# A change to a kernel

A Trainium2 kernel in raw Bass. Each change is traced through the code before it is run; then its result is given, and at the end why.

## The inputs

From the reference program:

~~~python
D_MODEL = 1024
BATCH = 1
SEQ = 256
DEPTH = 2
D_FF = 2816
DN_ALPHA = (2.0 * DEPTH) ** 0.25
DN_BETA = (8.0 * DEPTH) ** -0.25
LN_EPS = 1e-5
N_MOD = 9
RG_WIDTH = D_MODEL
RG_BLOCKS = 16
RG_BLOCK = RG_WIDTH // RG_BLOCKS
CONV_W = 4
RG_C = 8.0
GLA_HEADS = 4
GLA_DK = (D_MODEL // 2) // GLA_HEADS
GLA_DV = D_MODEL // GLA_HEADS
GLA_RANK = 16
GLA_TAU = 16.0
GLA_CHUNK = 64
EVEN_SPLITS = (RG_WIDTH, RG_WIDTH, GLA_HEADS * GLA_DK, GLA_HEADS * GLA_DK,
               GLA_HEADS * GLA_DV, GLA_HEADS * GLA_DV, GLA_RANK)
EVEN_OFFSETS = tuple(int(o) for o in np.cumsum(EVEN_SPLITS)[:-1])
EVEN_IN = sum(EVEN_SPLITS)
EVEN_MIX = RG_WIDTH + GLA_HEADS * GLA_DV
MLA_HEADS = 8
MLA_NOPE = 128
MLA_ROPE = 64
MLA_V = 128
MLA_Q_RANK = 256
MLA_KV_RANK = 128
MLA_QBLOCK = 128
ROPE_THETA = 10000.0
ODD_IN = MLA_Q_RANK + MLA_KV_RANK + MLA_ROPE
N_EVEN = (DEPTH + 1) // 2
N_ODD = DEPTH // 2
F32 = jnp.float32
N_HEADS = 8
KV_HEADS = 2
GROUP = N_HEADS // KV_HEADS
HEAD_DIM = 64
def setup_inputs(seed=0):
    out = dict(first_inputs(seed))
    for name, value in second_inputs(seed + 1).items():
        if name != "x":
            out[name + "_2"] = value
    return out
def setup_inputs(seed=0):
    import zlib
    import numpy as np
    out = dict(_drawn_inputs(seed))
    spreads = {}
    factors = {'mod_b': 5.397,
     'conv_b': 8.0,
     'rg_ba': 8.0,
     'rg_bx': 8.0,
     'gla_wa2': 3.506,
     'gla_ba': 8.0,
     'gla_norm_g': 8.0,
     'q_norm_g': 8.0,
     'kv_norm_g': 8.0,
     'rel_bias_2': 8.0,
     'norm_ffn1_2': 5.476,
     'norm_mix_2': 6.219,
     'q_norm_2': 8.0,
     'k_norm_2': 8.0,
     'sink_2': 8.0,
     'conv_b_2': 12.871,
     'conv_ln_g_2': 19.174,
     'conv_ln_b_2': 26.691,
     'norm_ffn2_2': 6.118,
     'norm_pe_2': 200.0}
    for name, (base, spread) in spreads.items():
        noise = np.random.default_rng([zlib.crc32(name.encode()), seed]).standard_normal(out[name].shape)
        drawn = base * np.exp(spread * noise) if base else spread * noise
        out[name] = __import__('jax').numpy.asarray(drawn.astype(out[name].dtype))
    for name, factor in factors.items():
        out[name] = (out[name] * factor).astype(out[name].dtype)
    return out
~~~

## The kernel

This version passes the check below. Parts that the changes do not touch are left out, as marked.

~~~python
import math
from contextlib import ExitStack
import numpy as np
import concourse.bass as bass
from concourse import mybir
# ... lines 6 to 11 stand in the diff
P = 128
T = 256
D = 1024
DM = D // P
DFF = 2816
DEPTH = 2
PAIRS = DFF // T
FFN_A = 2 * PAIRS
FFN_B = DFF // (2 * P)
BLK = 2048
RAW = 4
AHEAD = 2
START = 4
NVEC = DEPTH * 9
MODK = (NVEC - 2) * DM
MODRING = 4
MODSLOT = 16
RING_AT = 16512
HANK_AT = RING_AT + 4 * (2 * RAW * BLK + 3 * DM * T + 4 * PAIRS * T + 44 * T)
HANK_N = 8 * 384
MODS_AT = (0, 48, 72, 120, 128)
GATE_AT = (0, 2, 3, 5)
LATE = (0, 3)
ALPHA = (2.0 * DEPTH) ** 0.25
HEADS_G, DK, DV = 4, 128, 256
CHUNK = 64
TAU = 16.0
KVSLOT = (0, 2, 1)
TAPS = 31
PAD = TAPS // 2
MLA_SCALE = 192.0 ** -0.5
NEG = -1e30
NEG_INF = -1e9
EVEN_A = 4 + 1 + 2 + 2 + 4 + 4 + 4
EVEN_B = 8
ODD_A = 3
ODD_M = 3
ODD_B = 4
WIN_A = 2 + 1 + 1 + 4 + 8
LAYER2 = 2 * (FFN_A + FFN_B) + WIN_A + 2 + 2 + 4 + 4 + 1
NBLK = START + 4 * (FFN_A + FFN_B) + EVEN_A + EVEN_B + ODD_A + ODD_M + ODD_B + DEPTH * LAYER2
TAP_PLAN = {1: ((0, 0, 3), (0, 3, 3)), 2: ((0, 6, 3), (0, 9, 4)), 3: ((0, 13, 3), (0, 16, 4)),
            4: ((0, 20, 3), (0, 23, 4)), 5: ((0, 27, 4), (1, 0, 3)), 6: ((1, 3, 3), (1, 6, 4)),
            7: ((1, 10, 3), (1, 13, 4)), 8: ((1, 17, 3), (1, 20, 4)), 9: ((1, 24, 2), (1, 26, 2)),
            10: ((1, 28, 2), (1, 30, 1))}
PARAMS = [("c", 8), ("mod_b", NVEC * 8), ("ln_g", 48), ("ln_b", 48), ("chunkmask", 128), ("conv_w", 32), ("conv_b", 8),
          ("rg_ba", 8), ("rg_bx", 8), ("rg_lam", 8), ("gla_ba", 4), ("gla_norm_g", 2),
          ("q_norm_g", 2), ("kv_norm_g", 1), ("norms2", 64), ("q_norm_2", 2), ("k_norm_2", 2),
          ("sink_2", 16), ("conv_w_2", 2 * TAPS * 4), ("conv_b_2", 8), ("conv_ln_g_2", 8),
          ("conv_ln_b_2", 8), ("freq", 1), ("sign", 1), ("eps5", 1), ("eps5x4", 1), ("eps6", 1), ("eps_conv", 1), ("one", 1),
          ("ident", 128), ("flip", 128), ("meanones", 128), ("headones", 128)]
X_UPDATES = 4 + 2 * 4 * 4
AT = {}
NPAR = 0
for _name, _n in PARAMS:
    AT[_name] = (NPAR, _n)
    NPAR += _n
def build(nc, xT, xn, lnrows, gaterows, stream, start, mods, params, wbd, wa2, pT, pos, masks, onehot, rb, toep, outT):
    with ExitStack() as ctx:
# ... lines 71 to 74 left out
        def sem(name):
            return ctx.enter_context(nc.semaphore(name))
# ... lines 77 to 82 left out
        h_hi = sb("h_hi", [P, 2 * PAIRS, T], F32R)
# ... lines 84 to 93 left out
        par = sb("par", [P, NPAR])
        cin = sb("cin", [P, 8])
        cact = sb("cact", [P, 8])
        modc = sb("modc", [P, 48])
        gcol = sb("gcol", [P, 8])
        bcol = sb("bcol", [P, 8])
        rstd = sb("rstd", [P, 2, T])
        small = sb("small", [P, 64])
        posi = sc[:, 0, :].bitcast(I32)
        causal = sc[:, 42:44, :].rearrange("p a n -> p (a n)")
        wa2s = sc[0:16, 40:42, :].rearrange("p a n -> p (a n)")
        zas = sc[0:16, 42, :]
        scanmask = rstd[:, 1, :]
        rbs = sb("rbs", [33, 8])
        def col(name, i=0, n=1):
            return par[:, AT[name][0] + i:AT[name][0] + i + n]
        ident = col("ident", 0, 128)
        meanones = col("meanones", 0, 128)
        def turned(k):
            return sc[:, 32 + 2 * (k % 2):34 + 2 * (k % 2), :].rearrange("p a n -> p (a n)")
        cpad = sc[:, 23:28, :].rearrange("p a n -> p (a n)")[:, 0:4 * (T + 2 * PAD)]\
            .rearrange("p (c n) -> p c n", c=4)
        acc = ps("acc", [P, 4, 512])
        ab = ps("ab", [P, 2, 512])
        mb = ps("mb", [P, 2, 512])
        acc8 = acc[:].rearrange("p b (m t) -> p (b m) t", m=2)
        def v2(bank):
            return bank.rearrange("p (m t) -> p m t", m=2)
        xt = x[:].rearrange("p m t -> p (m t)").rearrange("p (t d) -> p t d", t=2)
        nt5 = sc[:, 0:8, :].rearrange("p m t -> p (m t)").rearrange("p (t d) -> p t d", t=2)
        stats = rstd[:, 0, 0:24].rearrange("p (k s) -> p k s", k=4)
        mv = rstd[:, 0, 24:28].rearrange("p (t s) -> p t s", t=2)
        tstd, trs, tnm, spare = rstd[:, 0, 28:30], rstd[:, 0, 30:32], rstd[:, 0, 32:34], rstd[:, 0, 34:35]
        def gate_of(n):
            return 1 if n in (1, 4) else 0
        def normed(n):
            return nt5 if n == 5 else xt
        gla_q = mb[:].rearrange("p b (m t) -> p (b m) t", m=2)
        gla_k = acc8[:, 4:8, :]
        gla_v = sc[:, 16:24, :].rearrange("p (t a) n -> p t (a n)", t=2)
        qdec, kinv, cums = sc[:, 32:36, :], sc[:, 36:40, :], sc[:, 40:44, :]
        kend = cums
        gla_s = kinv
        gla_o = sc[:, 8:16, :]
        def o_bank(h):
            return mb[:, h, :] if h < 2 else ab[:, h - 2, :]
        raw_ready = [sem(f"raw_ready{i}") for i in range(RAW)]
        hi_ready = sem("hi_ready")
        lo_ready = sem("lo_ready")
        blk_done = sem("blk_done")
        bank_evac = [sem("bank_evac0"), sem("bank_evac1")]
        prod_ready = sem("prod_ready")
        hhi_ready = sem("hhi_ready")
        h_ready = sem("h_ready")
        acc_done = sem("acc_done")
        params_in = sem("params_in")
        x_in = sem("x_in")
        c_in = sem("c_in")
# ... lines 152 to 157 stand in the diff
        mod_done = sem("mod_done")
        modcol_ready = sem("modcol_ready")
        modrow_ps = sem("modrow_ps")
        modrow_taken = sem("modrow_taken")
        gate_in = [sem("gate_in0"), sem("gate_in1")]
        ln_in = sem("ln_in")
        late_in = sem("late_in")
        tvar_ready = sem("tvar_ready")
        tstd_ready = sem("tstd_ready")
        trs_ready = sem("trs_ready")
        n0_ready = sem("n0_ready")
        n1_ready = sem("n1_ready")
        turned_ps = sem("turned_ps")
        ua_ready = sem("ua_ready")
        ud_ready = sem("ud_ready")
        affine_done = sem("affine_done")
        sq_ready = sem("sq_ready")
        sqsum_ready = sem("sqsum_ready")
        var_ready = sem("var_ready")
        std_ready = sem("std_ready")
        uhi_ready = sem("uhi_ready")
        u_ready = sem("u_ready")
        x_ready = sem("x_ready")
        rinv_ready = sem("rinv_ready")
        silu_ready = sem("silu_ready")
        g2_ready = sem("g2_ready")
        rcol_ps = sem("rcol_ps")
        rcol_ready = sem("rcol_ready")
        scaled = sem("scaled")
        csig_ready = sem("csig_ready")
        act_chain = sem("act_chain")
        dve_chain = sem("dve_chain")
        pool_chain = sem("pool_chain")
        small_in = sem("small_in")
        wbd_in = sem("wbd_in")
        lam_e = sem("lam_e")
        lam_ready = sem("lam_ready")
        gates_ps = sem("gates_ps")
        gates_evac = sem("gates_evac")
        p_ready = sem("p_ready")
        sqrtp_ready = sem("sqrtp_ready")
        onep_ready = sem("onep_ready")
        sqrtp_used = sem("sqrtp_used")
        kend_ready = sem("kend_ready")
        gz_ps = sem("gz_ps")
        gz_abs = sem("gz_abs")
        ln_ready = sem("ln_ready")
        gz_min = sem("gz_min")
        cum_ready = sem("cum_ready")
        decays_ready = sem("decays_ready")
        qk_ready = sem("qk_ready")
        sct_ps = sem("sct_ps")
        ket_ps = sem("ket_ps")
        sct_ready = sem("sct_ready")
        ket_ready = sem("ket_ready")
        kv_ps = sem("kv_ps")
        state_ready = sem("state_ready")
        o_ps = sem("o_ps")
# ... lines 216 to 249 left out
        bias_v = sem("bias_v")
        bias_v_ps = sem("bias_v_ps")
        bias_out = sem("bias_out")
        hank_in = sem("hank_in")
        hankhi_ready = sem("hankhi_ready")
        hanklo_ready = sem("hanklo_ready")
        oneh_in = sem("oneh_in")
        wsq_ready = sem("wsq_ready")
        wvar_ps = sem("wvar_ps")
        wln_ready = sem("wln_ready")
        wstd_ready = sem("wstd_ready")
        wqk_ready = sem("wqk_ready")
        tap_done = sem("tap_done")
        conv_ready = sem("conv_ready")
        csum_ready = sem("csum_ready")
        cmean_ps = sem("cmean_ps")
        czc_ready = sem("czc_ready")
        csq_ready = sem("csq_ready")
        cvar_ps = sem("cvar_ps")
        cstd_ready = sem("cstd_ready")
        cn2_ready = sem("cn2_ready")
        csilu_ready = sem("csilu_ready")
        chi_ready = sem("chi_ready")
        clo_ready = sem("clo_ready")
        sig_ready = sem("sig_ready")
        m1_ready = sem("m1_ready")
        comb_ready = sem("comb_ready")
        combhi_ready = sem("combhi_ready")
        comblo_ready = sem("comblo_ready")
        p_in = sem("p_in")
        phi_ready = sem("phi_ready")
        plo_ready = sem("plo_ready")
        out_done = sem("out_done")
        block = ctx.enter_context(nc.Block())
        def at(n, it, per=RAW):
            return n if it is None else it * per + n
        plan = []
        for l in range(DEPTH):
            plan += [("ffn", 2 * l), ("even" if l % 2 == 0 else "odd", l), ("ffn", 2 * l + 1)]
        Z, UF = 0, 8
        @block.sync
        def _(sp):
            for g in range(RAW):
                sp.dma_start(raw[:, g, :], stream[g]).then_inc(raw_ready[g], 16)
            for g in range(RAW, RAW + START):
                sp.wait_ge(lo_ready, g - RAW + 1)
                sp.dma_start(raw[:, g % RAW, :], stream[g]).then_inc(raw_ready[g % RAW], 16)
            with sp.Fori(0, NBLK // RAW - 2) as it:
                for j in range(RAW):
                    sp.wait_ge(blk_done, at(j + 1, it))
                    sp.dma_start(raw[:, j, :], stream[bass.ds(at(2 * RAW + j, it), 1)].rearrange("a p n -> p (a n)"))\
                        .then_inc(raw_ready[j], 16)
            for g in range(NBLK // RAW * RAW, NBLK):
                sp.wait_ge(blk_done, g - START - RAW + 1)
                sp.dma_start(raw[:, g % RAW, :], stream[g]).then_inc(raw_ready[g % RAW], 16)
            for q in range(4):
                sp.wait_ge(x_ready, X_UPDATES - 3 + q)
                sp.dma_start(outT[:, 2 * q:2 * q + 2, :], x[:, 2 * q:2 * q + 2, :]).then_inc(out_done, 16)
# ... lines 308 to 313 stand in the diff
                    pool.wait_ge(mod_done, i - MODRING + 1)
                pool.dma_start(modmem[:, i % MODRING, :], mods[i]).then_inc(mod_in[i % MODRING], 16)
            pool.wait_ge(bias_v, 1)
            pool.dma_start(toep, sc[0:8, 34:36, :].rearrange("p a n -> p (a n)")).then_inc(bias_out, 16)
            pool.wait_ge(bias_out, 16)
            pool.wait_ge(mod_done, MODK)
            pool.wait_ge(x_ready, 4)
            for h in range(8):
                pool.dma_start(hank[:, h, :], bass.AP(toep.tensor, h * 512, [[1, P], [1, 384]]))\
                    .then_inc(hank_in, 16)
            n = [0]
            def ffn(i):
                pool.wait_ge(rinv_ready, i + 1)
                r = rstd[:, 0, :].unsqueeze(1).broadcast_to([P, 2, T])
                with pool.Fori(0, PAIRS) as it:
                    pool.wait_ge(silu_ready, at(n[0] + 1, it, 1))
                    nc.gpsimd.tensor_tensor(gated, gated, r, ALU.mult).then_inc(g2_ready, 1)
                n[0] += PAIRS
            for l in range(DEPTH):
                ffn(4 * l)
                ffn(4 * l + 2)
        @block.scalar
        def _(act):
            g = [START]
            a = [0]
            links = [0]
            ph = [0]
            cnt = {"norm": 0, "var": 0, "uf": 0, "x": 0, "h": 0}
            def link(ins):
                links[0] += 1
                ins.then_inc(act_chain, 1)
                act.wait_ge(act_chain, links[0])
            def split_hi(n, it=None):
                if n >= NBLK:
                    return
                act.wait_ge(raw_ready[n % RAW], at(16 * (n // RAW + 1), it, 16))
                nc.scalar.activation(whi[:, n % RAW, :], raw[:, n % RAW, :], ACT.Copy).then_inc(hi_ready, 1)
            def done(n, it=None):
                act.wait_ge(blk_done, at(n - START + 1, it))
            def evac(func, out, in_, **kw):
                done(g[0])
                split_hi(g[0] + AHEAD)
                nc.scalar.activation(out, in_, func, **kw).then_inc(bank_evac[a[0] % 2], 1)
                a[0] += 1
                g[0] += 1
            def pass_by(n=1):
                for _ in range(n):
                    done(g[0])
                    split_hi(g[0] + AHEAD)
                    g[0] += 1
            def skip():
                a[0] += 1
                split_hi(g[0] + AHEAD)
                g[0] += 1
            def ffn_pair(n, k, j, it):
                b = (a[0] + 2 * k) % 2
                done(n + 2 * k, it)
                split_hi(n + 2 * k + AHEAD, it)
# ... lines 372 to 375 left out
                nc.scalar.activation(h_hi[:, o, :], prod, ACT.Copy).then_inc(hhi_ready, 1)
# ... lines 377 to 426 left out
            def norm1(n):
                nc.scalar.activation(spare, col("one"), ACT.Sqrt)
# ... lines 429 to 479 left out
            def ffn2_pair(n, k, j, it):
# ... lines 481 to 487 left out
                nc.scalar.activation(h_hi[:, o, :], prod, ACT.Copy).then_inc(hhi_ready, 1)
            def gate_blocks(func, n):
                for i in range(n):
# ... lines 491 to 497 left out
                    nc.scalar.activation(h_hi[:, o:o + 2, :], prod, ACT.Copy).then_inc(hhi_ready, 1)
                    a[0] += 1
                    g[0] += 1
            def even():
# ... lines 502 to 507 left out
                nc.scalar.activation(small[:, 16:24], small[:, 8:16], ACT.Ln, bias=col("one")).then_inc(lam_e, 1)
# ... lines 509 to 523 left out
                nc.scalar.activation(sc[:, 8:16, :], sc[:, 32:40, :], ACT.Identity, bias=col("one")).then_inc(onep_ready, 1)
# ... lines 525 to 534 left out
                nc.scalar.activation(kinv, kinv, ACT.Ln, bias=col("one")).then_inc(ln_ready, 1)
# ... lines 536 to 551 left out
                nc.scalar.activation(sc[:, 40:44, :].rearrange("p a n -> p (a n)"),
                                     acc[:, 0:2, :].rearrange("p a n -> p (a n)"), ACT.Copy).then_inc(ket_ready, 1)
# ... lines 554 to 573 left out
            def attend(n, i, scale, sinks):
# ... lines 575 to 597 left out
                if 1 <= i <= 8:
# ... lines 599 to 603 left out
                    nc.scalar.activation(turned(k)[:, 0:w], acc[:, k % 2, 0:w], ACT.Copy).then_inc(pt_ready, 1)
                if 2 <= i <= 9:
                    h = i - 2
                    k = n + h
                    if causal_:
                        act.wait_ge(pv_ps, k + 1)
                        nc.scalar.activation(h_hi[:, h, :], ab[:, k % 2, 0:T], ACT.Copy).then_inc(ohi_ready, 1)
                    elif h % 2:
                        act.wait_ge(pv_ps, k + 1)
                        nc.scalar.activation(h_hi[:, h // 2, :], acc[:, 2 + (k // 2) % 2, 0:T], ACT.Copy)\
                            .then_inc(ohi_ready, 1)
            def odd():
# ... lines 616 to 635 left out
                nc.scalar.activation(h_hi[:, 16:18, :], sc[:, 37:39, :], ACT.Copy).then_inc(cnhi_ready, 1)
# ... lines 637 to 646 left out
                nc.scalar.activation(h_hi[:, 18, :], sc[:, 39, :], ACT.Copy).then_inc(cnhi_ready, 1)
# ... lines 648 to 653 left out
                for q in range(4):
                    part(up_ps, 0, q)
                    nc.scalar.activation(sc[:, 2 * q:2 * q + 2, :], v2(acc[:, q, :]), ACT.Copy).then_inc(nope_evac, 1)
# ... lines 657 to 661 left out
                for j, q in enumerate((0, 2, 1, 3)):
                    act.wait_ge(kn_ps, j + 1)
                    nc.scalar.activation(sc[:, 8 + 2 * q:10 + 2 * q, :], v2(acc[:, q, :]), ACT.Copy).then_inc(kn_evac, 1)
                split_hi(g[0] + AHEAD)
                for j, q in enumerate((0, 2, 1, 3)):
                    part(v_ps, 0, j)
                    nc.scalar.activation(sc[:, 16 + 2 * q:18 + 2 * q, :], v2(acc[:, q, :]), ACT.Copy).then_inc(v_evac, 1)
# ... lines 669 to 674 left out
            def window(l):
# ... lines 676 to 693 left out
                for j in range(12):
                    split_hi(g[0] + AHEAD)
                    if j == 0:
                        act.wait_ge(wvar_ps, l + 1)
                        for i in range(3):
                            bank = [mb[:, 0, :], mb[:, 1, :], acc[:, 0, :]][i]
                            ins = nc.scalar.activation(sc[:, 32 + 2 * i:34 + 2 * i, :], v2(bank), ACT.Ln,
# ... lines 701 to 722 left out
                nc.scalar.activation(small[:, 60 + l:61 + l], col("one"), ACT.Sqrt)
                act.wait_ge(cvar_ps, l + 1)
                nc.scalar.activation(rstd[:, 1, :], mb[:, 1, 0:T], ACT.Sqrt, bias=col("eps_conv")).then_inc(cstd_ready, 1)
                nc.scalar.activation(small[:, 62 + l:63 + l], col("one"), ACT.Silu)
                split_hi(g[0] + 1 + AHEAD)
                for q in range(2):
# ... lines 729 to 734 left out
                    nc.scalar.activation(h_hi[:, 4 + 2 * q:6 + 2 * q, :], sc[:, 36 + 2 * q:38 + 2 * q, :], ACT.Copy)\
# ... lines 736 to 741 left out
                for q in range(4):
                    act.wait_ge(comb_ready, 4 * l + q + 1)
                    nc.scalar.activation(h_hi[:, 8 + 2 * q:10 + 2 * q, :], sc[:, 2 * q:2 * q + 2, :], ACT.Copy)\
# ... lines 745 to 748 left out
            def extra(l):
                act.dma_start(sc[:, 32:34, :], pT[l]).then_inc(p_in, 16)
                for i in range(4):
# ... lines 752 to 757 left out
                    if i == 0:
                        act.wait_ge(p_in, 16 * (l + 1))
                        nc.scalar.activation(h_hi[:, 0:2, :], sc[:, 32:34, :], ACT.Copy).then_inc(phi_ready, 1)
# ... lines 761 to 807 left out
        def _(dve):
# ... lines 809 to 848 left out
            def ffn_pair(n, k, j, it):
# ... lines 850 to 858 left out
                nc.vector.tensor_tensor(h_lo[:, o, :], prod, h_hi[:, o, :].bitcast(F32), ALU.subtract)\
                    .then_inc(h_ready, 1)
                dve.wait_ge(h_ready, at(cnt["hhi"] + k + 1, it, 2))
            def ffn2_pair(n, k, j, it):
# ... lines 863 to 873 left out
                nc.vector.tensor_tensor(h_lo[:, o, :], prod, h_hi[:, o, :].bitcast(F32), ALU.subtract)\
# ... lines 875 to 979 left out
            def norm1(n):
# ... lines 981 to 984 left out
                def gated_sum(k):
                    c = k % 2
                    acc_wait(k)
                    return nc.vector.scalar_tensor_tensor(out=sc[:, 8 + 2 * c:10 + 2 * c, :].rearrange("p a n -> p (a n)"),
                                                          in0=gate[:, 512 * c:512 * c + 512], scalar=1.0,
                                                          in1=acc[:, k, :], op0=ALU.add, op1=ALU.mult)
# ... lines 991 to 1014 left out
                for p in range(2):
                    part = slice(256 * p, 256 * p + 256)
# ... lines 1017 to 1098 left out
            def x_update(q, scale, add):
                acc_wait(q)
                xq = x[:, 2 * q:2 * q + 2, :]
                if add is None:
                    nc.vector.scalar_tensor_tensor(out=xq, in0=v2(acc[:, q, :]), scalar=scale, in1=xq,
                                                   op0=ALU.mult, op1=ALU.add).then_inc(x_ready, 1)
                else:
                    link(nc.vector.tensor_tensor(add[:, 2 * q:2 * q + 2, :], v2(acc[:, q, :]),
# ... lines 1107 to 1112 left out
            def gate_blocks(vals, n):
                for i in range(n):
# ... lines 1115 to 1124 left out
                    nc.vector.tensor_tensor(h_lo[:, o:o + 2, :], prod, h_hi[:, o:o + 2, :].bitcast(F32),
                                            ALU.subtract).then_inc(h_ready, 1)
            def even():
# ... lines 1128 to 1131 left out
                for i in range(4):
                    done(g[0])
                    bank = v2(ab[:, a[0] % 2, :])
                    for m in (2 * i, 2 * i + 1):
                        ins = nc.vector.tensor_scalar(sc[:, m, :], bank[:, m % 2, :], col("conv_w", 24 + m),
                                                      col("conv_b", m), ALU.mult, ALU.add)
                    link(ins)
                    for s in (1, 2, 3):
                        for m in (2 * i, 2 * i + 1):
                            ins = nc.vector.scalar_tensor_tensor(
                                out=sc[:, m, s:T], in0=bank[:, m % 2, 0:T - s], scalar=col("conv_w", 8 * (3 - s) + m),
# ... lines 1143 to 1268 left out
            def rest(n, h, sinks):
                k = n + h
                if sinks is None:
                    dve.wait_ge(ohi_ready, h + 1)
                    nc.vector.tensor_tensor(h_lo[:, h, :], ab[:, k % 2, 0:T], h_hi[:, h, :].bitcast(F32),
                                            ALU.subtract).then_inc(olo_ready, 1)
                elif h % 2:
                    dve.wait_ge(ohi_ready, 8 + 4 * sinks + h // 2 + 1)
                    nc.vector.tensor_tensor(h_lo[:, h // 2, :], acc[:, 2 + (k // 2) % 2, 0:T],
                                            h_hi[:, h // 2, :].bitcast(F32), ALU.subtract).then_inc(olo_ready, 1)
            def odd():
# ... lines 1280 to 1299 left out
                def norm_c(i, n, r):
# ... lines 1301 to 1308 left out
                    nc.vector.tensor_tensor(h_lo[:, 16 + i:16 + i + n, :], sc[:, 37 + i:37 + i + n, :],
                                            h_hi[:, 16 + i:16 + i + n, :].bitcast(F32), ALU.subtract).then_inc(cnlo_ready, 1)
# ... lines 1311 to 1322 left out
                for j, q in enumerate((0, 2, 1, 3)):
# ... lines 1324 to 1328 left out
                    ins = nc.vector.tensor_tensor(sc[:, o:o + 2, :], v2(acc[:, q, :]), cosb if q < 2 else sinb, ALU.mult)
# ... lines 1330 to 1346 left out
            def window(l):
# ... lines 1348 to 1426 left out
                for q in range(4):
                    if q % 2 == 0:
                        dve.wait_ge(chi_ready, 2 * l + q // 2 + 1)
                        nc.vector.tensor_tensor(h_lo[:, 4 + q:6 + q, :], sc[:, 36 + q:38 + q, :],
                                                h_hi[:, 4 + q:6 + q, :].bitcast(F32), ALU.subtract).then_inc(clo_ready, 1)
                    acc_wait(q)
                    ins = nc.vector.tensor_tensor(sc[:, 2 * q:2 * q + 2, :], v2(acc[:, q, :]), sc[:, 2 * q:2 * q + 2, :],
# ... lines 1434 to 1441 left out
                def comb_lo(q):
                    dve.wait_ge(combhi_ready, 4 * l + q + 1)
                    nc.vector.tensor_tensor(h_lo[:, 8 + 2 * q:10 + 2 * q, :], sc[:, 2 * q:2 * q + 2, :],
                                            h_hi[:, 8 + 2 * q:10 + 2 * q, :].bitcast(F32), ALU.subtract).then_inc(comblo_ready, 1)
                for q in range(4):
                    acc_wait(q)
                    link(nc.vector.tensor_tensor(sc[:, 8 + 2 * q:10 + 2 * q, :], v2(acc[:, q, :]),
# ... lines 1449 to 1455 left out
            def extra(l):
                for i in range(4):
                    scaled_evac(sc[:, 16 + 2 * i:18 + 2 * i, :])
                    step()
                    if i == 0:
                        dve.wait_ge(phi_ready, l + 1)
                        nc.vector.tensor_tensor(h_lo[:, 0:2, :], sc[:, 32:34, :], h_hi[:, 0:2, :].bitcast(F32),
# ... lines 1463 to 1529 left out
        def _(pe):
            g = [START]
            a = [0]
            cnt = {"acc": 0, "z": 0, "sq": 0, "h": 0, "u": 0, "x": 0, "row": 0}
            def mm3(out, whi_, wlo_, xhi_, xlo_, first, last, wl=True):
# ... lines 1535 to 1538 left out
                for i, (l, r) in enumerate(pairs):
                    ins = nc.tensor.matmul(out, l, r, start=first and i == 0, stop=last and i == 2,
                                           skip_group_check=True)
# ... lines 1542 to 1555 left out
            def own_block(bank):
# ... lines 1557 to 1560 left out
                for m in range(2):
                    for k in range(DM):
                        ins = mm3(bank[:, m * T:m * T + T], wh[:, k, m * P:m * P + P], wl[:, k, m * P:m * P + P],
# ... lines 1564 to 1634 left out
            def group(n, xh, xl, i, t, cs, first, last):
                wh = whi[:, n % RAW, :].rearrange("p (k d) -> p k d", k=2)
                wl = wlo[:, n % RAW, :].rearrange("p (k d) -> p k d", k=2)
                for k in range(2):
                    hh = xh[:, i + k, t * P:t * P + P]
                    hl = xl[:, i + k, t * P:t * P + P]
                    for l, w in ((hh, wh), (hh, wl), (hl, wh)):
                        for c in cs:
                            ins = nc.tensor.matmul(acc[:, 2 * t + c, :], l, w[:, k, 512 * c:512 * c + 512],
                                                   start=first and k == 0 and w is wh and l is hh,
                                                   stop=last and k == 1 and l is hl, skip_group_check=True)
                return ins
            def d_block(i, first):
                n = g[0]
                split_ready(n)
                for t in range(2):
                    ins = group(n, h_hi, h_lo, 2 * i, t, (0, 1), first, False)
                ins.then_inc(blk_done, 1)
                g[0] += 1
            def d_last(i):
                n = g[0]
                split_ready(n + 1)
                for t in range(2):
                    for c in range(2):
                        group(n, h_hi, h_lo, 2 * i, t, (c,), False, False)
                        ins = group(n + 1, h_hi, h_lo, 2 * i + 2, t, (c,), False, True)
# ... lines 1661 to 1683 left out
                src = sc[:, MODSLOT + 4 * v:MODSLOT + 4 * v + 4, :].rearrange("p a n -> p (a n)")
                for c in range(2):
                    ins = nc.tensor.matmul(mb[:, c, :], meanones, src[:, 512 * c:512 * c + 512], start=True, stop=True)
                ins.then_inc(modrow_ps, 1)
            def ffn_a(behind=None):
                first_block()
                if behind is not None:
                    behind()
                a_static(1)
                with pe.Fori(0, 5) as it:
                    for j in range(RAW):
                        a_block(g[0] + j, a[0] + j, it)
                g[0] += 20
                a[0] += 20
            def ffn(f, behind=None):
                ffn_a(behind)
                vecs = (MODS_AT[f + 1] - MODS_AT[f]) // DM
                for i in range(FFN_B - 2):
                    if 1 <= i <= min(vecs, 5):
                        mod_rows(f, i - 1)
                    pe.wait_ge(h_ready, cnt["h"] + i + 1)
                    d_block(i, i == 0)
                if vecs > 5:
                    mod_rows(f, 5)
                cnt["h"] += FFN_B
                pe.wait_ge(h_ready, cnt["h"])
                d_last(FFN_B - 2)
            def ffn2(behind):
                ffn_a(behind)
                pe.wait_ge(h_ready, cnt["h"] + 1)
                b_block(g[0], h_hi, h_lo, 0, None, True)
                with pe.Fori(0, 2) as it:
                    for j in range(RAW):
                        pe.wait_ge(h_ready, at(cnt["h"] + 2 + j, it))
                        b_block(g[0] + 1 + j, h_hi, h_lo, 2 + 2 * j, it)
                g[0] += 9
                cnt["h"] += FFN_B
                pe.wait_ge(h_ready, cnt["h"])
                b_last(g[0], h_hi, h_lo, 18)
                g[0] += 2
            def norm1(n):
                def turn(t, ms):
                    for m in ms:
                        ins = nc.tensor.transpose(acc8[:, m, t * P:t * P + P], normed(n)[:, t, m * P:m * P + P], ident)
                        if t and m % 2:
                            ins.then_inc(turned_ps, 1)
                pe.wait_ge(n0_ready, 2 * n + 1)
                turn(0, range(0, 4))
                pe.wait_ge(tvar_ready, 2 * n + 2)
                turn(0, range(4, 8))
                pe.wait_ge(n1_ready, 2 * n + 1)
                turn(1, range(0, 2))
                pe.wait_ge(n1_ready, 2 * n + 2)
                turn(1, range(2, 4))
                pe.wait_ge(n0_ready, 2 * n + 2)
                turn(1, range(4, 8))
            def squares():
                cnt["sq"] += 1
                pe.wait_ge(sqsum_ready, cnt["sq"])
# ... lines 1743 to 1748 stand in the diff
                                 start=True, stop=True).then_inc(bias_v_ps, 1)
            def even():
                first_block()
                a_static(3)
                a_static(1, (0,))
                wb = sc[:, UF:UF + 8, :].rearrange("p a n -> p (a n)").rearrange("p (j m c) -> p j m c", j=2, m=DM)
                pe.wait_ge(wbd_in, 16)
                pe.wait_ge(bank_evac[(a[0] - 2) % 2], (a[0] - 2) // 2 + 1)
                pe.wait_ge(bank_evac[(a[0] - 1) % 2], (a[0] - 1) // 2 + 1)
                for m in range(DM):
                    if m >= 4:
                        pe.wait_ge(gates_evac, m - 3)
                    for j in range(2):
                        ins = nc.tensor.matmul(acc8[:, 2 * (m % 4) + j, :], wb[:, j, m, :], sc[:, m, :], start=True, stop=True)
                    ins.then_inc(gates_ps, 1)
                pe.wait_ge(modrow_taken, cnt["row"])
                own_block(mb[:, 0, :])
                pe.wait_ge(small_in, 32)
                pe.wait_ge(gates_evac, DM)
                for h in range(HEADS_G):
                    ins = nc.tensor.matmul(acc8[:, h, :], wa2s[:, h * P:h * P + P], zas, start=True, stop=True)
                ins.then_inc(gz_ps, 1)
                own_block(mb[:, 1, :])
                own_block(acc[:, 2, :])
                own_block(acc[:, 3, :])
                for _ in range(4):
                    t_block()
                pe.wait_ge(qk_ready, 1)
                for h in range(HEADS_G):
                    for t in range(2):
                        ins = nc.tensor.matmul(mb[:, h // 2, (2 * (h % 2) + t) * P:(2 * (h % 2) + t) * P + P],
                                               kinv[:, h, t * P:t * P + P], qdec[:, h, t * P:t * P + P],
                                               start=True, stop=True)
                ins.then_inc(sct_ps, 1)
                for h in range(HEADS_G):
                    for t in range(2):
                        ins = nc.tensor.transpose(acc[:, h // 2, (2 * (h % 2) + t) * P:(2 * (h % 2) + t) * P + P],
                                                  kend[:, h, t * P:t * P + P], ident)
                ins.then_inc(ket_ps, 1)
                vv = gla_v
                kt = sc[:, 40:44, :].rearrange("p h (t d) -> p h t d", t=2)
                for i in (1, 2):
                    pe.wait_ge(bank_evac[(a[0] - i) % 2], (a[0] - i) // 2 + 1)
                pe.wait_ge(ket_ready, 1)
                def kv(h):
                    out = acc8[:, 4:7, :] if h % 2 == 0 else acc8[:, 0:3, :]
                    if h >= 2:
                        pe.wait_ge(state_ready, h - 1)
                    for n in range(3):
                        r = slice(64 * (n % 2), 64 * (n % 2) + 64)
                        ins = nc.tensor.matmul(out[:, KVSLOT[n], :], kt[r, h, n // 2, :], vv[r, n // 2, DV * h:DV * h + DV],
                                               start=True, stop=True)
                    ins.then_inc(kv_ps, 1)
                kv(0)
                kv(1)
                pe.wait_ge(sct_ready, 1)
                st8 = gla_s.rearrange("p h (t i) -> p h t i", t=2)
                for h in range(HEADS_G):
                    pe.wait_ge(state_ready, h + 1)
                    st = sc[:, 0:3, :] if h % 2 == 0 else sc[:, 3:6, :]
                    for d in range(2):
                        for t in range(2):
                            base = d * T + t * P
                            nc.tensor.matmul(o_bank(h)[:, base:base + P], vv[:, t, DV * h + P * d:DV * h + P * d + P],
                                             st8[:, h, t, :], start=True, stop=False, skip_group_check=True)
                            for n in (2 * t, 2 * t + 1):
                                if n == 0:
                                    continue
                                ins = nc.tensor.matmul(o_bank(h)[:, d * T + 64 * n:d * T + 64 * n + 64],
                                                       st[:, n - 1, P * d:P * d + P], qdec[:, h, 64 * n:64 * n + 64],
                                                       start=False, stop=True, skip_group_check=True)
# ... lines 1820 to 1832 left out
            def attend(n, i, qk, v, sinks):
                causal_ = sinks is None
                if i < 8:
# ... lines 1836 to 1838 left out
                    for qb in range(2):
                        terms = qk(i, qb)
                        for c, (l, r, at0, w) in enumerate(terms):
                            o = qb * T + at0
                            ins = nc.tensor.matmul(mb[:, k % 2, o:o + w], l, r, start=(c == 0),
                                                   stop=(c == len(terms) - 1), skip_group_check=True)
                    ins.then_inc(s_ps, 1)
                if 1 <= i <= 8:
# ... lines 1847 to 1849 left out
                    for j, (kt, qb) in enumerate([(0, 0), (0, 1), (1, 1)] if causal_ else [(0, 0), (0, 1), (1, 0), (1, 1)]):
                        ins = nc.tensor.transpose(acc[:, k % 2, j * P:j * P + P], pb[:, qb, kt * P:kt * P + P], ident)
                    ins.then_inc(pt_ps, 1)
                if 2 <= i <= 9:
# ... lines 1854 to 1856 left out
                    if causal_:
                        if h >= 2:
                            pe.wait_ge(olo_ready, h - 1)
                        nc.tensor.matmul(ab[:, k % 2, 0:T], v(h, 0), turned(k)[:, 0:T], start=True, stop=False,
                                         skip_group_check=True)
                        ins = nc.tensor.matmul(ab[:, k % 2, P:T], v(h, 1), turned(k)[:, T:T + P], start=False,
                                               stop=True, skip_group_check=True)
                    else:
                        if h >= 4:
                            pe.wait_ge(olo_ready, 8 + 4 * sinks + h // 2 - 1)
                        out = acc[64 * (h % 2):64 * (h % 2) + 64, 2 + (k // 2) % 2, 0:T]
# ... lines 1868 to 1871 left out
            def odd():
# ... lines 1873 to 1893 left out
                def up(order, taken):
# ... lines 1895 to 1898 left out
                    for j, q in enumerate(order):
                        if taken is not None:
                            pe.wait_ge(taken, q + 1)
                        for m in (2 * q, 2 * q + 1):
                            for k in range(2):
                                ins = mm3(acc8[:, m, :], wh[:, k, m * P:m * P + P], wl[:, k, m * P:m * P + P],
                                          h_hi[:, 16 + k, :], h_lo[:, 16 + k, :], k == 0 and m % 2 == 0, k == 1)
# ... lines 1906 to 1914 left out
                for j, q in enumerate((0, 2, 1, 3)):
                    pe.wait_ge(rope_evac, j + 1)
                    for m in (2 * q, 2 * q + 1):
                        ins = mm3(acc8[:, m, :], wh[:, m * P:m * P + P], wl[:, m * P:m * P + P], h_hi[:, 18, :], h_lo[:, 18, :],
                                  m % 2 == 0, True)
                    ins.then_inc(kn_ps, 1)
                for j, q in enumerate((0, 2, 1, 3)):
                    t, c = q // 2, q % 2
                    pe.wait_ge(kn_evac, j + 1)
                    ins = mm3(acc[:, q, :], wh[:, D + 512 * c:D + 512 * c + 512], wl[:, D + 512 * c:D + 512 * c + 512],
                              h_hi[:, 18, t * P:t * P + P], h_lo[:, 18, t * P:t * P + P], True, True, False)
                    ins.then_inc(v_ps if j < 3 else blk_done, 1)
                g[0] += 1
                def qk(h, qb):
                    r = slice(64 * (h % 2), 64 * (h % 2) + 64)
# ... lines 1930 to 1932 left out
                            (ident, causal[:, P:2 * P], n - P, P)]
                vv = sc[:, 16:24, :].rearrange("p (t a) n -> p t (a n)", t=2)
                pe.wait_ge(causal_in, 16)
                pe.wait_ge(wqk_ready, 2)
                for i in range(10):
                    if i == 2:
                        pe.wait_ge(v_evac, 4)
                    attend(0, i, qk, lambda h, kt: vv[:, kt, h * P:h * P + P], None)
                d_blocks(ODD_B, False)
            def window(l):
                first_block()
                squares()
                a_static(2)
                pe.wait_ge(rinv_ready, 4 * l + 2)
                for t in range(2):
                    ins = nc.tensor.matmul(mb[:, 0, t:t + 1], rstd[:, 0, t * P:t * P + P], ident[:, 0:1],
                                           start=True, stop=True)
                ins.then_inc(rcol_ps, 1)
                t_block(P)
                a_static(1)
                pe.wait_ge(rcol_ready, l + 1)
                pe.wait_ge(wsq_ready, l + 1)
                for i in range(6):
                    out = [mb[:, 0, :], mb[:, 1, :], acc[:, 0, :]][i // 2][:, (i % 2) * T:(i % 2) * T + T]
                    ins = nc.tensor.matmul(out, col("headones", 0, 128), sc[:, 32 + i, :], start=True, stop=True)
                ins.then_inc(wvar_ps, 1)
                def qk(h, qb):
                    r = slice(64 * (h % 2), 64 * (h % 2) + 64)
                    return [(sc[r, 16 + h // 2, qb * P:qb * P + P], sc[r, 20 + h // 4, :], 0, T),
                            (flip[:], hank_hi[:, h, P * (1 - qb):P * (1 - qb) + T], 0, T),
                            (flip[:], hank_lo[:, h, P * (1 - qb):P * (1 - qb) + T], 0, T)]
                vw = sc[:, 22, :].rearrange("p (t n) -> p t n", t=2)
                for j in range(1, 12):
                    a_static(1)
                    if j == 1:
                        pe.wait_ge(wqk_ready, 3 + l)
                        pe.wait_ge(hanklo_ready, 1)
                    attend(8 + 8 * l, j - 1, qk, lambda h, kt: vw[:, kt, 64 * (h // 4):64 * (h // 4) + 64], l)
                pe.wait_ge(conv_ready, l + 1)
                nc.tensor.matmul(mb[:, 0, 0:T], meanones, sc[:, 32, :], start=True, stop=True).then_inc(cmean_ps, 1)
                pe.wait_ge(olo_ready, 8 + 4 * l + 4)
                def variance():
                    pe.wait_ge(csum_ready, l + 1)
                    nc.tensor.matmul(mb[:, 1, 0:T], meanones, sc[:, 36, :], start=True, stop=True).then_inc(cvar_ps, 1)
                b_block(g[0], h_hi, h_lo, 0, None, True, False, None, variance)
                b_block(g[0] + 1, h_hi, h_lo, 2, None, False, True)
                pe.wait_ge(clo_ready, 2 * l + 1)
                b_block(g[0] + 2, h_hi, h_lo, 4, None, True, False, (m1_ready, 4 * l))
                pe.wait_ge(clo_ready, 2 * l + 2)
                b_block(g[0] + 3, h_hi, h_lo, 6, None, False, True)
                for i in range(2):
                    pe.wait_ge(comblo_ready, 4 * l + i + 1)
                    b_block(g[0] + 4 + i, h_hi, h_lo, 8 + 2 * i, None, i == 0, False, (comb_ready, 4 * l) if i == 0 else None)
                pe.wait_ge(comblo_ready, 4 * l + 4)
                b_last(g[0] + 6, h_hi, h_lo, 12)
                g[0] += 8
            def extra(l):
                first_block()
                squares()
# ... lines 1992 to 1997 stand in the diff
                for m in range(DM):
                    ins = nc.tensor.matmul(mb[:, 1, 8 * v + m:8 * v + m + 1],
                                           sc[:, 4 * v:4 * v + 4, :].rearrange("p a n -> p (a n)")[:, m * P:m * P + P],
                                           col("one"), start=True, stop=True)
            ins.then_inc(startacc, 1)
            for l in range(DEPTH):
                ffn(2 * l)
                norm1(3 * l)
                if l == 0:
                    even()
                else:
                    odd()
                norm1(3 * l + 1)
                ffn(2 * l + 1, spread_bias if l == 1 else None)
                norm1(3 * l + 2)
            for l in range(DEPTH):
                ffn2(squares)
                window(l)
                ffn2(squares)
                extra(l)
def bucket_table():
    rel = np.arange(512) - 255
    n = np.abs(rel)
    nf = np.maximum(n, 1).astype(np.float32)
    large = 8 + (np.log(nf / np.float32(8)) / np.float32(math.log(16)) * np.float32(8)).astype(np.int32)
    bucket = np.where(rel > 0, 16, 0) + np.where(n < 8, n, np.minimum(large, 15))
    out = np.zeros((33, 512), np.float32)
    inside = n <= 128
    out[bucket[inside], np.nonzero(inside)[0]] = 1.0
    out[32, ~inside] = 1.0
    return out
def cols(v):
    v = np.asarray(v).reshape(-1, P)
    return v.T
def down(w):
    return w.reshape(DM, P, T).transpose(1, 0, 2).reshape(P, BLK)
def up(w):
    return w.reshape(2, P, D).transpose(1, 0, 2).reshape(P, BLK)
def lay_out(i):
    i = {k: np.asarray(v) for k, v in i.items()}
    blocks = []
    def downs(w):
        for c in range(0, w.shape[1], T):
            blocks.append(down(w[:, c:c + T]))
    def ups(w):
        for k in range(0, w.shape[0], 2 * P):
            blocks.append(up(w[k:k + 2 * P]))
    def padded(w, n):
        return np.concatenate([w, np.zeros((w.shape[0], n - w.shape[1]), np.float32)], 1)
    def ffn(w1, w2):
        for c in range(0, DFF, T):
            blocks.append(down(w1[:, c:c + T]))
            blocks.append(down(w1[:, DFF + c:DFF + c + T]))
        ups(w2)
    mw = i["mod_w"].reshape(DEPTH, DM, P, 9, D).transpose(0, 3, 1, 2, 4).reshape(NVEC, DM, P, D)
    heads = [np.concatenate([mw[0, k], mw[1, k]], 1) for k in range(DM)]
    blocks += heads[:START]
    mods = mw[2:].reshape(MODK, P, D)
# ... lines 2056 to 2105 left out
    parts = {
# ... lines 2107 to 2117 left out
        "one": np.ones((P, 1)),
# ... lines 2119 to 2124 left out
    for j, name in enumerate(("rg_wa", "rg_wx")):
        for n in range(16):
            r = slice(64 * (n % 2), 64 * (n % 2) + 64)
# ... lines 2128 to 2151 left out
~~~

## The check

Each version is built for the chip and then run in the instruction-level simulator with its race detector on. The run must end, and the outputs must be finite and agree with the reference within bounds. A version can fail by a data race, a semaphore race, a deadlock, NaN or inf, wrong values, a read of memory that it has not written, or a refusal by the build. The simulator fills memory that was never written with NaN and refuses most reads of bytes that still belong to an earlier tile. The race detector takes semaphore waits and drains, with what follows from them, as order. Queue order serves between TensorE's matmuls and transposes, except in the row-tile case below; on another engine it does not order a compute instruction's write after an earlier compute instruction's read, whatever the distance. It also counts as data races, when nothing orders them, two engines on one PSUM bank and 32-partition quadrant, reads included; two matmuls from different row tiles of one tiling mode into one bank and quadrant; and two Pool instructions in which different Q7 cores both read or both write the same 16 partitions, the cores being counted from each operand's start partition. A wait on an engine's compute instruction covers its earlier compute instructions. Most reads of SBUF or PSUM bytes last written under another tensor's name are refused, padding included.

## Change 1, to the kernel above

~~~diff
--- before.py
+++ after.py
@@ -6,6 +6,7 @@
 F32 = mybir.dt.float32
 F32R = mybir.dt.float32r
 I32 = mybir.dt.int32
+BF16 = mybir.dt.bfloat16
 ALU = mybir.AluOpType
 ACT = mybir.ActivationFunctionType
 AX_X = mybir.AxisListType.X
@@ -152,6 +153,7 @@
         start_in = [sem(f"start_in{i}") for i in range(DM - START)]
         cact_ready = sem("cact_ready")
         startacc = sem("startacc")
+        idle_ready = sem("idle_ready")
         startsum = sem("startsum")
         startcols = sem("startcols")
         mod_in = [sem(f"mod_in{i}") for i in range(MODRING)]
@@ -308,6 +310,8 @@
             sp.wait_ge(out_done, 64)
         @block.gpsimd
         def _(pool):
+            nc.gpsimd.memset(h_hi[:, 0:4, :].bitcast(F32), 0.0)
+            nc.gpsimd.memset(h_hi[:, 4:8, :].bitcast(F32), 0.0).then_inc(idle_ready, 1)
             pool.wait_ge(startsum, 1)
             for i in range(MODK):
                 if i >= MODRING:
@@ -1743,6 +1747,33 @@
                 for m in range(2):
                     ins = nc.tensor.matmul(mb[:, 1, 0:T], meanones, sc[:, Z + m, :], start=(m == 0), stop=(m == 1))
                 ins.then_inc(var_ready, 1)
+            def warm():
+                pe.wait_ge(idle_ready, 1)
+                hf = h_hi[:, 0:4, :].rearrange("p a n -> p (a n)")
+                pf = h_hi[:, 4:8, :].rearrange("p a n -> p (a n)").bitcast(F32)
+                bf = pf.bitcast(BF16)
+                def one(bank, l, r):
+                    nc.tensor.matmul(bank, l, r, start=True, stop=True, skip_group_check=True)
+                for i in range(40):
+                    one(acc[:, i % 4, 0:256], hf[:, 0:P], hf[:, 256:512])
+                for i in range(8):
+                    one(acc[:, i % 4, 0:512], hf[:, 0:P], hf[:, 256:768])
+                for i in range(8):
+                    one(acc[:, i % 4, 0:384], hf[:, 0:P], hf[:, 256:640])
+                for i in range(12):
+                    r = slice(64 * (i % 2), 64 * (i % 2) + 64)
+                    one(acc[:, i % 2, 0:256], hf[r, 0:P], hf[r, 256:512])
+                for i in range(8):
+                    r = slice(0, 64)
+                    one(acc[:, i % 2, 0:256], hf[r, 0:P], hf[r, 256:512])
+                for i in range(8):
+                    one(acc[:, i % 4, 0:256], bf[:, 0:P], bf[:, 256:512])
+                for i in range(8):
+                    one(acc[:, i % 4, 0:512], bf[:, 0:P], bf[:, 256:768])
+                for i in range(4):
+                    one(acc[:, i % 4, 0:256], pf[:, 0:P], pf[:, 256:512])
+                for i in range(8):
+                    one(acc[0:64, i % 4, 0:256], hf[:, 0:64], hf[:, 256:512])
             def spread_bias():
                 pe.wait_ge(oneh_in, 32)
                 nc.tensor.matmul(mb[0:8, 0, :], rbs[:, :], sc[0:33, 32:34, :].rearrange("p a n -> p (a n)"),
@@ -1992,6 +2023,7 @@
                 a_static(3)
                 pe.wait_ge(plo_ready, l + 1)
                 b_static(h_hi, h_lo, 1)
+            warm()
             pe.wait_ge(params_in, 16)
             pe.wait_ge(startsum, 1)
             for v in range(2):
~~~

### Trace

1. The hunks in order.
- A `BF16` alias is added.
- A semaphore `idle_ready` is added.
- GpSimd gains two memsets of `h_hi[:, 0:4, :]` and `h_hi[:, 4:8, :]`, seen as F32. The second increments `idle_ready` by 1.
- `warm()` is defined on TensorE. It waits on `idle_ready`, then issues nine loops of matmuls on views of `h_hi[:, 0:8, :]` into `acc` banks 0 to 3.
- `warm()` is called first in the TensorE body, before `pe.wait_ge(params_in, 16)`.

2. Alias and semaphore. `BF16` serves only the view `bf`. `idle_ready` has one incrementer and one waiter: the count goes 0 to 1, and the wait asks for 1. No other printed line touches it, so no second increment can meet the wait. The memsets wait on nothing, so TensorE is released. No hang and no semaphore race arise here.

3. Does every byte that the matmuls read get written? `h_hi` has 2 * 11 = 22 slots of 256. Slots 0 to 3 make `hf` 1024 wide, and the widest slice is `hf[:, 256:768]`. Slots 4 to 7 make `pf` 1024 fp32 wide, and as `bf` 2048 wide; the widest reads are `pf[:, 256:512]` and `bf[:, 256:768]`. All of these are inside the zeroed regions, on 128 partitions, under the name `h_hi`. The wait names the second memset and covers the first as an earlier instruction of the same engine. The two memsets write different bytes and read nothing; both start at partition 0, so each Q7 core serves the same 16 partitions in both. No unwritten read follows.

4. Are the operands legal? Both operands sit in SBUF and the output in PSUM. Outputs are 256, 384 or 512 fp32 columns from the start of a bank, so each fits in 2 KiB. `acc[0:64, i % 4, 0:256]` has 64 output partitions for a stationary slice of 64 columns. The half-height operands start at partitions 0 and 64, both legal row positions. The fp32 loop uses two `pf` views and the bf16 loop two `bf` views, so types match within each matmul. The fp32r views read bytes that a memset wrote as F32; whether the builder objects to that is not shown by any printed line, and the Trainium skill does not say. This stays a small doubt.

5. Do zeros left in `h_hi` or `acc` spoil later results? Zero times zero gives finite zeros. Later accumulation groups on `acc` open with `start=True`, for example `start=first and k == 0 and ...` in `group`. Later writers of `h_hi`, such as `h_hi[:, o, :]` on ScalarE, follow work made from matmuls that TensorE issues after `warm()`. The exact waits in `ffn_pair` are partly left out, but `done(n + 2 * k, it)` waits on `blk_done`, which TensorE raises later. Values seem unharmed.

6. Bank order among the full-height loops. The first loop runs i = 0, 1, ..., 39 on banks 0, 1, ..., 3; the next two run eight trips each. All use K = 128 at row 0, so there is only one row tile, and the Trainium skill's PSUM page says that matmuls start and complete in program order. The check takes queue order there. This part closes.

7. The alternating loop of 12. Trip 0 reads rows 0:64 and writes bank 0. Trip 1 reads rows 64:128 and writes bank 1. Trip 6 has rows 0:64 and bank 0. Trip 11 has rows 64:128 and bank 1. The parity of `r` and that of the bank go together, so within the loop row tile 0 owns bank 0 and row tile 64 owns bank 1. The change from K = 128 to K = 64 is a change of tiling mode, which the stated rule on row tiles does not count. Taken alone the loop closes.

8. The loop of 8 that follows: does it keep that pairing? Its lines are `r = slice(0, 64)` and `one(acc[:, i % 2, 0:256], hf[r, 0:P], hf[r, 256:512])`. Trip 0 is row tile 0 into bank 0, last written by row tile 0. Trip 1 is row tile 0 into bank 1, columns 0:256, all four quadrants. The last writer of bank 1 is trip 11 of the loop before, from row tile 64, at the same columns and partitions. Both have K = 64 and M = 128, so they are in one tiling mode.

9. Does anything order those two? Between them stands one matmul, trip 0 of the second loop, into bank 0. `one` issues only a `nc.tensor.matmul` with no `then_inc`, and `warm()` has no wait after `idle_ready`. Queue order is then the only order left. The Trainium skill's PSUM page states that different row tiles may not access one bank at the same time and that software must synchronise them; two TensorE writes from different row tiles of one tiling mode into one bank and quadrant raise a collision. The check says that queue order does not serve across row tiles of one tiling mode in one bank and quadrant. The pair is therefore unordered on every schedule. Trips 3, 5 and 7 of the second loop write bank 1 from row tile 0 as well, against the row-64 trips 1, 3, 5, 7, 9 and 11 of the loop before.

10. Passing code for contrast: `KVSLOT = (0, 2, 1)` puts the row-64 product n = 1 in slot 2 of the three, in another bank than slots 0 and 1, where n = 0 and n = 2 land. `kv` from h = 2 waits on `state_ready` before reusing those banks. The window `qk` pairs `64 * (h % 2)` with `mb[:, k % 2]`. Such separation or a wait is what the boundary in step 9 lacks.

11. The remaining loops. The bf16, fp32 and M = 64 loops use all 128 rows at row 0, another tiling mode than K = 64, and include no second row tile. The startup products go to `mb`, not `acc`. Nothing further appears there.

12. Weighing. The bank 1 conflict between the row-64 trips and the following row-0 trips is present in straight-line code near the start, on every schedule, and needs no data to appear. It ranks above the doubt on fp32r views of memset bytes, which would be a refusal at build. The forecast is a data race reported on `acc` bank 1.

Verdict before the run: it fails with a data race (chance of passing: 8 in 100).

### Result

The version failed with a data race.

~~~text
PsumBankConflict: PSUM bank conflict (core 0): PE WRITE(acc) and the earlier PE WRITE(acc) both use PSUM bank 1, partitions 0-31, and nothing orders them: the earlier instruction is PE instruction #68 and engine PE is only synchronized with PE instructions through #0. PSUM collision: two Tensor Engine matmuls from different row tiles (stationary operands at SBUF partitions 64 and 0, tiling mode 64x128) write the same PSUM bank quadrant (partitions 0-127 and 0-127) without ordering. The PE array runs different row tiles of one tiling mode concurrently; on trn2 this is NRT error 1004 (PSUM_COLLISION) at 4 or more fp32 columns per matmul and silently wrong sums at 1-2 columns.
Prior Instruction I-5608 :  PE Matmult out=[dt.float32@acc_set+512:[[2048, 128], [1, 256]]] in=[dt.float32r@h_hi_set+360704:[[5632, 64], [1, 256]], dt.float32r@h_hi_set+360448:[[5632, 64], [1, 128]]] start_tensor_calc=True stop_tensor_calc=True tile_size=(64, 128) tile_position=(64, 0) 
Current Instruction I-5610 :  PE Matmult out=[dt.float32@acc_set+512:[[2048, 128], [1, 256]]] in=[dt.float32r@h_hi_set+256:[[5632, 64], [1, 256]], dt.float32r@h_hi_set:[[5632, 64], [1, 128]]] start_tensor_calc=True stop_tensor_calc=True tile_size=(64, 128) tile_position=(0, 0) 
~~~

## Trying a fix

Steps 8 and 9 found this. Instruction I-5608, at SBUF partition 64, is trip 11 of the 12-trip loop; I-5610, at partition 0, is trip 1 of the next loop. Both write `acc` bank 1 in mode 64x128. The later loop needs banks that row tile 64 never wrote.

~~~diff
--- before.py
+++ after.py
@@ -1766,5 +1766,5 @@
                 for i in range(8):
                     r = slice(0, 64)
-                    one(acc[:, i % 2, 0:256], hf[r, 0:P], hf[r, 256:512])
+                    one(acc[:, 2 + i % 2, 0:256], hf[r, 0:P], hf[r, 256:512])
                 for i in range(8):
                     one(acc[:, i % 4, 0:256], bf[:, 0:P], bf[:, 256:512])
~~~

The eight row-0 trips now write banks 2 and 3, which only 128-row matmuls wrote before, a different tiling mode. Shapes and trip counts stay. Later, `kv` writes `acc8` slot 6, bank 3, from row 64, but only after `ket_ready`, which likely follows `ket_ps` and so every warm matmul. What remains is a fault that the first one hid, such as an early access to `acc` or `h_hi` in a left-out line; that risk looks small. Chance of passing: 90 in 100.

The patched version passed the check.

The pass confirms that banks 2 and 3 free the eight row-0 trips of the conflict in the simulator; the patched version was not run on a chip. It cures the fault, keeps every matmul and adds no wait. It gives up only the placing of those trips in banks 0 and 1. A semaphore that trip 11 of the first loop increments, with a TensorE wait on it before the second loop, would also order the pair. That `ket_ready` follows `ket_ps` was a guess at left-out lines.

## Why change 1 failed

The deciding rule, in the check and the Trainium skill's PSUM page, is that queue order does not serve between row tiles of one tiling mode in one bank and quadrant. Before the change none of these matmuls existed; the printed row-64 products had their own bank or a wait, as step 10 shows.

A chip could be harmed if the two writes overlap in time: the page reports the error measured for such writes at 4 or more fp32 columns, and these have 256. This version was not run on a chip.

The trace in hindsight. Steps 8 and 9 decided it and hold. Step 4's doubt, whether the builder refuses fp32r views of bytes that a memset wrote as F32, is settled for the builder and simulator: the patched version keeps those lines. Step 7's claim that the change from K = 128 to K = 64 is not counted also fits, since the patched version keeps that boundary and passes. Step 5 rested partly on the left-out lines of `ffn_pair`; the pass supports its finding in the simulator. On the chip these points are not run.

To carry over. Check each matmul's row tile, PSUM bank and quadrants against every earlier matmul of the same tiling mode that no wait or drain orders before it, in earlier loops as well as within its own. Matmuls that stand between the two do not order them.
